# A change to a kernel

A Trainium2 kernel in Tile for eight cores. Each change is traced through the code before it is run; then its result is given, and at the end why.

## The inputs

From the reference program:

~~~python
D_MODEL = 1024
BATCH = 1
SEQ = 1024
DEPTH = 2
N_A_LAYERS = DEPTH // 2
N_B_LAYERS = DEPTH - N_A_LAYERS
A_HEADS = 8
A_HEAD_DIM = 64
A_INNER = A_HEADS * 2 * A_HEAD_DIM
B_HEADS = 16
B_KV_HEADS = 2
B_HEAD_DIM = 64
B_GROUP = B_HEADS // B_KV_HEADS
B_INNER = B_HEADS * B_HEAD_DIM
WINDOW = 128
Q_BLOCK = 128
EPS = 1e-6
ADA_STD = 0.02
kernel_name = "yoco_diffattn_swa_sink_hybrid"
_drawn_inputs = setup_float32
def setup_float32(seed: int = 0) -> dict:
    key = jax.random.key(0)
    ks = iter(jax.random.split(key, 32))
    nrm = lambda shape, std: std * jax.random.normal(next(ks), shape, dtype=jnp.float32)
    gain = lambda shape: 1.0 + nrm(shape, 0.02)
    d = D_MODEL
    kv_width = 2 * B_KV_HEADS * B_HEAD_DIM
    return {
        "x": nrm((BATCH, SEQ, d), 1.0),
        "c": nrm((BATCH, d), 1.0),
        "a_norm_g": gain((N_A_LAYERS, d)),
        "a_ada_w": nrm((N_A_LAYERS, d, 3 * d), ADA_STD),
        "a_ada_b": nrm((N_A_LAYERS, 3 * d), 0.02),
        "a_w_in": nrm((N_A_LAYERS, d, 4 * A_INNER), d ** -0.5),
        "a_q_norm_g": gain((N_A_LAYERS, A_HEAD_DIM)),
        "a_k_norm_g": gain((N_A_LAYERS, A_HEAD_DIM)),
        "a_lambda_q1": nrm((N_A_LAYERS, A_HEAD_DIM), 0.1),
        "a_lambda_k1": nrm((N_A_LAYERS, A_HEAD_DIM), 0.1),
        "a_lambda_q2": nrm((N_A_LAYERS, A_HEAD_DIM), 0.1),
        "a_lambda_k2": nrm((N_A_LAYERS, A_HEAD_DIM), 0.1),
        "a_subln_g": gain((N_A_LAYERS, 2 * A_HEAD_DIM)),
        "a_w_out": nrm((N_A_LAYERS, A_INNER, d), A_INNER ** -0.5),
        "kv_norm_g": gain((d,)),
        "kv_ada_w": nrm((d, 2 * d), ADA_STD),
        "kv_ada_b": nrm((2 * d,), 0.02),
        "w_kv": nrm((d, kv_width), d ** -0.5),
        "kv_k_norm_g": gain((B_HEAD_DIM,)),
        "b_norm_g": gain((N_B_LAYERS, d)),
        "b_ada_w": nrm((N_B_LAYERS, d, 3 * d), ADA_STD),
        "b_ada_b": nrm((N_B_LAYERS, 3 * d), 0.02),
        "b_w_in": nrm((N_B_LAYERS, d, 2 * B_INNER), d ** -0.5),
        "b_q_norm_g": gain((N_B_LAYERS, B_HEAD_DIM)),
        "b_sinks": nrm((N_B_LAYERS, B_HEADS), 0.5),
        "b_w_out": nrm((N_B_LAYERS, B_INNER, d), B_INNER ** -0.5),
    }
def setup_float32(seed=0):
    import zlib
    import numpy as np
    out = dict(_drawn_inputs(seed))
    spreads = {}
    factors = {'a_norm_g': 8.0,
     'a_ada_b': 3.403,
     'a_q_norm_g': 8.0,
     'a_k_norm_g': 8.0,
     'a_lambda_q1': 4.281,
     'a_lambda_k1': 8.0,
     'a_lambda_q2': 8.0,
     'a_subln_g': 8.0,
     'kv_norm_g': 8.0,
     'kv_ada_b': 8.0,
     'kv_k_norm_g': 8.0,
     'b_norm_g': 8.0,
     'b_ada_b': 7.593,
     'b_q_norm_g': 8.0,
     'b_sinks': 6.439}
    for name, (base, spread) in spreads.items():
        noise = np.random.default_rng([zlib.crc32(name.encode()), seed]).standard_normal(out[name].shape)
        drawn = base * np.exp(spread * noise) if base else spread * noise
        out[name] = __import__('jax').numpy.asarray(drawn.astype(out[name].dtype))
    for name, factor in factors.items():
        out[name] = (out[name] * factor).astype(out[name].dtype)
    return out
def setup_inputs():
    return {k: jnp.asarray(v).astype(jnp.bfloat16) for k, v in setup_float32(0).items()}
~~~

## The kernel

This version passes the check below. Parts that the changes do not touch are left out, as marked.

~~~python
from concourse import bass, mybir
from concourse.kernels.custom_comms.mesh import (
    tile_mesh_allgather_device,
    tile_mesh_alltoall_device,
)
from concourse.replica_groups import get_cc_xor_peer_info
F32 = mybir.dt.float32
F16 = mybir.dt.float16
BF = mybir.dt.bfloat16
ALU = mybir.AluOpType
ACT = mybir.ActivationFunctionType
AX = mybir.AxisListType
RG = [list(range(8))]
EPS = 1e-6
ALL = ("core_a", "core_b", "hbm")
def input_shard_spec():
    return {
        "a_ada_w": (None, None, ALL),
        "a_ada_b": (None, ALL),
        "kv_ada_w": (None, ALL),
        "kv_ada_b": (ALL,),
# ... lines 22 to 27 stand in the diff
    pid = nc.partition_id()
    from contextlib import ExitStack
    es = ExitStack()
    with es:
        const = es.enter_context(tc.sbuf_pool(name="const", bufs=1))
        wts = es.enter_context(tc.sbuf_pool(name="wts", bufs=1))
        ps_cm = tc.psum_pool(name="psa", bufs=1)
        ps = ps_cm.__enter__()
# ... lines 36 to 39 left out
        crow = early.tile([8, 128], BF, name="crow")
        x_own = const.tile([128, 1024], BF, name="x_own")
        wada_a = early.tile([128, 8, 384], BF, name="wada_a", tag="wada")
        w_in = wts.tile([128, 8, 512], BF, name="w_in")
# ... lines 44 to 48 left out
        front = tc.manual_schedule(engines={E.SP, E.PE, E.DVE, E.Activation, E.Pool})
        front.__enter__()
        nc.scalar.dma_start(out=crow[:], in_=ins["c"][0, :].rearrange("(a p) -> a p", p=128))
        for k0 in (0, 4):
            nc.sync.dma_start(out=wada_a[:, k0:k0 + 4, :],
# ... lines 54 to 58 left out
        vrow2 = early.tile([21, 128], BF, name="vrow2")
# ... lines 60 to 65 left out
        def load_small(i0, i1):
            for i in range(i0, i1):
                o = sum(n for _, n in smalls[:i])
                nm, n = smalls[i]
# ... lines 70 to 72 left out
        def late_loads(after):
            def ld(out, in_):
                d = nc.sync.dma_start(out=out, in_=in_)
                tc.add_manual_dep(d.ins, after.ins.name, sync_dep, reason="pace loads behind the first exchange")
            wada_b = early.tile([128, 8, 640], BF, name="wada_b", tag="wada")
# ... lines 78 to 80 left out
            for d in [ld_win(2), ld_win(3)]:
                tc.add_manual_dep(d.ins, after.ins.name, sync_dep, reason="pace loads behind the first exchange")
# ... lines 83 to 90 left out
        idf = const.tile([128, 128], F32, name="idf")
# ... lines 92 to 100 left out
        idb = const.tile([128, 128], BF, name="idb")
        nc.vector.tensor_copy(out=idb[:], in_=idf[:])
        idh = const.tile([128, 128], F16, name="idh")
# ... lines 104 to 108 left out
        ones_h = const.tile([128, 128], F16, name="ones_h")
# ... lines 110 to 114 left out
        def rsq(dst, ss, n, width, eps=EPS):
            tmp = const.tile([128, width], F32, name="rsq_tmp", tag=f"rsq{width}", bufs=2)
            nc.gpsimd.tensor_scalar(out=tmp[:], in0=ss, scalar1=1.0 / n, scalar2=eps, op0=ALU.mult, op1=ALU.add)
            return nc.gpsimd.tensor_tensor(out=dst, in0=tmp[:], in1=nh[:, 0:width], op=ALU.pow)
# ... lines 119 to 127 left out
        schl = const.tile([128, 8, 2], F16, name="schl")
# ... lines 129 to 137 left out
        slope = const.tile([128, 1], F32, name="slope")
        flag = const.tile([128, 1], F32, name="flag")
# ... lines 140 to 144 left out
        def columns(rows, n, name):
            vp = ps.tile([128, n], BF, name="vp", tag="tr", bufs=3)
            nc.tensor.transpose(vp[:], rows[0:n, :], idb[0:n, 0:n])
            v = const.tile([128, n], F32, name=name)
            nc.vector.tensor_copy(out=v[:], in_=vp[:])
            return v
        vec = columns(vrow, 11, "vec")
        def gate_diags(vec24, name):
            dg = const.tile([128, 8, 128], F16, name=name, tag="dg")
            for k in range(8):
                nc.scalar.activation(out=dg[:, k, :], in_=idf[:], func=ACT.Copy, scale=vec24[:, 16 + k:17 + k])
            return dg
        def gate_rows(dg, dst, tag, bufs):
            for hf in range(2):
                gp = ps.tile([128, 512], F32, name="gp", tag=tag, bufs=bufs)
                nc.tensor.matmul(gp[:], lhsT=ones_h[:], rhs=dg[:, hf * 4:hf * 4 + 4, :].rearrange("p a b -> p (a b)"),
                                 start=True, stop=True)
                nc.scalar.copy(out=dst[:, hf * 512:(hf + 1) * 512], in_=gp[:])
        gate_a = const.tile([128, 1024], F16, name="gate_a")
        gate_b = const.tile([128, 1024], F16, name="gate_b")
        def ada(w, nv, bias, name, extra=0):
            pt = ps.tile([128, nv, 2], F32, name=f"adaps_{name}", tag="tr", bufs=3)
            for v in range(nv):
                for k in range(8):
                    nc.tensor.matmul(pt[:, v, :], lhsT=w[:, k, v * 128:(v + 1) * 128], rhs=schl[:, k, :],
                                     start=(k == 0), stop=(k == 7))
            mine = const.tile([128, nv + extra], F32, name=f"mine_{name}")
            nc.vector.tensor_reduce(out=mine[:, 0:nv], in_=pt[:], axis=AX.X, op=ALU.add)
            last = nc.vector.tensor_tensor(out=mine[:, 0:nv], in0=mine[:, 0:nv], in1=bias, op=ALU.add)
            ev = const.tile([128, 8, nv + extra], F32, name=f"every_{name}")
            return mine, ev, last
        mA, evA, mA_i = ada(wada_a, 3, vec[:, 8:11], "a", 1)
# ... lines 177 to 182 left out
        xT = const.tile([128, 8, 1024], BF, name="xT")
        with tc.collective(replica_groups=RG, shared_outs=[evA[:], xT[:]], sems=2) as cc:
            n0 = cc.remote_dma_broadcast_einops(evA[:], mA[:], remote_sem=cc.sems[0], repeat="R p f -> S p R f")
            n1 = cc.remote_dma_broadcast_einops(xT[:], xTo[:].rearrange("p a b -> p (a b)"), remote_sem=cc.sems[1],
                                                repeat="R p f -> S p R f")
            cc.wait_inc(cc.sems[0], n0, acquire=[evA[:]])
            cc.wait_inc(cc.sems[1], n1, acquire=[xT[:]])
        load_small(7, 10)
        nd = const.tile([128, 256], F32, name="nd")
# ... lines 192 to 199 left out
        biasA = const.tile([128, 1024], F32, name="biasA")
# ... lines 201 to 205 left out
        adaA = const.tile([128, 24], F32, name="adaA")
        adaA_i = nc.vector.tensor_copy(out=adaA[:].rearrange("p (r f) -> p r f", r=8), in_=evA[:, :, 0:3])
        wada_b, w_oa, w_kv, w_bi = late_loads(adaA_i)
        gs = const.tile([128, 8], F32, name="gs")
        nc.vector.scalar_tensor_tensor(out=gs[:], in0=adaA[:, 8:16], scalar=1.0, in1=vec[:, 0:8],
                                       op0=ALU.add, op1=ALU.mult)
        shl = const.tile([128, 8, 2], F16, name="shl")
        nc.vector.tensor_copy(out=shl[:, :, 0], in_=adaA[:, 0:8])
        nc.vector.tensor_tensor(out=shl[:, :, 1], in0=adaA[:, 0:8], in1=shl[:, :, 0], op=ALU.subtract)
        whi = wts.tile([128, 8, 512], F16, name="whi")
        wlo = wts.tile([128, 8, 256], F16, name="wlo")
        sW = const.tile([128, 512], F32, name="sW")
        srw = const.tile([2, 512], F32, name="srw")
        def shift_mm(c):
            sps = ps.tile([2, 256], F32, name="sps", tag="tr", bufs=3)
# ... lines 221 to 223 left out
        def shift_bc(c):
            sbp = ps.tile([128, 256], F32, name="sbp", tag="tr", bufs=3)
            nc.tensor.matmul(sbp[:], lhsT=ones_f[:], rhs=srw[:, c], start=True, stop=True)
            nc.scalar.copy(out=sW[:, c], in_=sbp[:])
        work_cm = tc.sbuf_pool(name="worka", bufs=1)
        work = work_cm.__enter__()
        qkT = work.tile([128, 4, 1024], F16, name="qkT")
        vz = work.tile([128, 8, 256], F16, name="vz")
# ... lines 232 to 246 stand in the diff
            else:
                pqs[t] = pq = ps.tile([128, 512], F32, name="pq", tag="mm", bufs=1)
            for k in range(8):
                for w in (whi, wlo):
                    nc.tensor.matmul(pq[:, 0:256], lhsT=xT[:, t, k * 128:(k + 1) * 128], rhs=w[:, k, 0:256],
                                     start=(k == 0 and w is whi), stop=(k == 7 and w is wlo))
        def first_vz(t):
# ... lines 254 to 379 stand in the diff
                nc.vector.tensor_scalar(out=whi[:, k, 0:256], in0=w_in[:, k, 0:256], scalar1=gs[:, k:k + 1],
                                        scalar2=None, op0=ALU.mult)
            else:
                nc.scalar.activation(out=whi[:, k, 0:256], in_=w_in[:, k, 0:256], func=ACT.Copy, scale=gs[:, k:k + 1])
            if k == 4:
                nc.vector.tensor_copy(out=srw[:, 0:256], in_=sps_a[:])
            nc.vector.scalar_tensor_tensor(out=wlo[:, k, :], in0=w_in[:, k, 0:256], scalar=gs[:, k:k + 1],
                                           in1=whi[:, k, 0:256], op0=ALU.mult, op1=ALU.subtract)
# ... lines 388 to 394 stand in the diff
                                        scalar2=None, op0=ALU.mult)
            else:
                nc.scalar.activation(out=whi[:, k, 256:512], in_=w_in[:, k, 256:512], func=ACT.Copy,
                                     scale=gs[:, k:k + 1])
        sps_b = shift_mm(slice(256, 512))
        first_vz(0)
        nc.vector.tensor_copy(out=srw[:, 256:512], in_=sps_b[:])
# ... lines 402 to 532 stand in the diff
        nc.vector.tensor_copy(out=bvv[:].rearrange("p (r f) -> p r f", r=8), in_=evB[:, :, 2:5])
        gkv = const.tile([128, 8], F32, name="gkv")
        nc.vector.scalar_tensor_tensor(out=gkv[:], in0=kvv[:, 8:16], scalar=1.0, in1=vec2[:, 0:8],
                                       op0=ALU.add, op1=ALU.mult)
        gb = const.tile([128, 8], F32, name="gb")
        nc.vector.scalar_tensor_tensor(out=gb[:], in0=bvv[:, 8:16], scalar=1.0, in1=vec2[:, 8:16],
                                       op0=ALU.add, op1=ALU.mult)
        work_cm.__exit__(None, None, None)
        early_cm.__exit__(None, None, None)
        ps_cm.__exit__(None, None, None)
        ps = es.enter_context(tc.psum_pool(name="psb", bufs=1, reuse_waits="tile"))
        work = es.enter_context(tc.sbuf_pool(name="workb", bufs=1, reuse_waits="tile"))
        def mm(name, shape=(128, 512)):
            return ps.tile(list(shape), F32, name=name, tag="mm", bufs=3)
        oA = work.tile([128, 8, 128], F16, name="oA")
        tile_mesh_alltoall_device(tc, oA[:], oT[:], "R p S f -> S p R f", replica_groups=RG)
        dgB = gate_diags(bvv, "dgB")
        gate_rows(dgB, gate_b, "tr", 2)
        kprev = work.tile([128, 3, 128], F16, name="kprev")
# ... lines 552 to 555 left out
        wm = ps.tile([128, 512], F32, name="wm2", tag="s", bufs=3)
        for _ in range(6):
            nc.tensor.matmul(wm[:], lhsT=idh[:], rhs=whi[:, 0, :], start=True, stop=True)
        h_tok = work.tile([128, 1024], F32, name="h_tok")
        hss = work.tile([128, 4], F32, name="hss")
        for qd in range(4):
            cs = slice(qd * 256, (qd + 1) * 256)
            hp = mm("hp")
            for r in range(8):
                first = nc.tensor.matmul(hp[:, 0:256], lhsT=oA[:, r, :], rhs=w_oa[:, r, cs], start=(r == 0), stop=(r == 7))
# ... lines 566 to 574 left out
        tc.add_manual_dep(wl.ins, got_oa.ins.name, sync_dep, reason="keep the exchange ahead of the load")
# ... lines 576 to 583 left out
        for hf in range(2):
# ... lines 585 to 589 left out
        for hf in range(2):
            nc.vector.tensor_copy(out=hnT[:, hf * 4:hf * 4 + 4, :], in_=tn[hf][:])
            for m in range(hf * 4, hf * 4 + 4):
                nc.vector.tensor_scalar(out=ukv[:, m, :], in0=hnT[:, m, :], scalar1=gkv[:, m:m + 1],
                                        scalar2=kvv[:, m:m + 1], op0=ALU.mult, op1=ALU.add)
                nc.scalar.activation(out=ub[:, m, :], in_=hnT[:, m, :], func=ACT.Identity, scale=gb[:, m:m + 1],
                                     bias=bvv[:, m:m + 1])
# ... lines 597 to 612 left out
        nc.scalar.copy(out=kcur[:, 2, :], in_=kp[:, 128:256])
# ... lines 614 to 645 left out
        with tc.collective(replica_groups=RG, shared_outs=[kprev[:]], sems=1,
# ... lines 647 to 728 left out
            on = work.tile([128, n, 64], F32, name="on", tag=f"on{n}", bufs=2)
# ... lines 730 to 781 left out
        with tc.collective(replica_groups=RG, shared_outs=[w_bi[:, 0:4, :]], sems=4,
# ... lines 783 to 800 left out
~~~

## The check

Each version is built for the chip and then run in the instruction-level simulator with its race detector on. The run must end, and the outputs must be finite and agree with the reference within bounds. A version can fail by a data race, a semaphore race, a deadlock, NaN or inf, wrong values, a read of memory that it has not written, or a refusal by the build. The simulator fills memory that was never written with NaN and refuses most reads of bytes that still belong to an earlier tile. Tile gives a tile its slot at its first write; tiles of one tag take their slots in the order in which the code first writes them, while other ready work may be reordered; a deadlock over slots is found when the kernel is built. The race detector takes semaphore waits and drains, with what follows from them, as order. Queue order serves between TensorE's matmuls and transposes, except in the row-tile case below; on another engine it does not order a compute instruction's write after an earlier compute instruction's read, whatever the distance. It also counts as data races, when nothing orders them, two engines on one PSUM bank and 32-partition quadrant, reads included; two matmuls from different row tiles of one tiling mode into one bank and quadrant; and two Pool instructions in which different Q7 cores both read or both write the same 16 partitions, the cores being counted from each operand's start partition. A wait on an engine's compute instruction covers its earlier compute instructions. Most reads of SBUF or PSUM bytes last written under another tensor's name are refused, padding included.

## Change 1, to the kernel above

~~~diff
--- before.py
+++ after.py
@@ -22,6 +22,56 @@
         "b_ada_w": (None, None, ALL),
         "b_ada_b": (None, ALL),
     }
+class Plan:
+    LAT = 0.17
+    def __init__(self, bufs, slack=0.15):
+        self.bufs, self.slack, self.ops, self.names, self.group = bufs, slack, [], {}, 0.0
+    def add(self, name, eng, cost, fn, deps=(), alloc=(), free=(), at=0.0, bias=0.0):
+        op = dict(name=name, eng=eng, cost=cost, fn=fn, deps=[d for d in deps if d is not None], alloc=alloc, free=free,
+                  at=at, bias=bias + self.group)
+        self.ops.append(op)
+        self.names[name] = op
+        return name
+    def run(self):
+        tail = {}
+        for op in reversed(self.ops):
+            after = [tail[o["name"]] for o in self.ops if op["name"] in o["deps"]]
+            tail[op["name"]] = op["cost"] + self.LAT + max(after, default=0.0)
+        end, engine, taken, freed, emitted = {}, {}, {}, {}, []
+        left = list(self.ops)
+        while left:
+            ready = []
+            for op in left:
+                if any(d not in end for d in op["deps"]):
+                    continue
+                t = max([op["at"], engine.get(op["eng"], 0.0)] + [
+                    end[d] + (self.LAT if self.names[d]["eng"] != op["eng"] else 0.0) for d in op["deps"]])
+                need = {}
+                for tag, _ in op["alloc"]:
+                    n = len(taken.get(tag, ())) + need.get(tag, 0)
+                    need[tag] = need.get(tag, 0) + 1
+                    if n >= self.bufs[tag]:
+                        old = taken[tag][n - self.bufs[tag]] if n - self.bufs[tag] < len(taken[tag]) else None
+                        if old is None or (tag, old) not in freed:
+                            t = None
+                            break
+                        t = max(t, freed[tag, old] + self.LAT)
+                if t is not None:
+                    ready.append((t, op))
+            assert ready, [o["name"] for o in left]
+            t0, first = min(ready, key=lambda r: r[0])
+            same = [r for r in ready if r[1]["eng"] == first["eng"] and r[0] <= t0 + self.slack]
+            t, op = max(same, key=lambda r: tail[r[1]["name"]] + r[1]["bias"])
+            left.remove(op)
+            end[op["name"]] = engine[op["eng"]] = t + op["cost"]
+            for tag, key in op["alloc"]:
+                taken.setdefault(tag, []).append(key)
+            for tag, key in op["free"]:
+                freed[tag, key] = end[op["name"]]
+            emitted.append((t, len(emitted), op))
+        for t, _, op in sorted(emitted, key=lambda e: e[:2]):
+            op["fn"]()
+        return max(end.values())
 def kernel(tc, ins, outs):
     nc = tc.nc
     out = outs[0]
@@ -232,15 +282,6 @@
         z_sb = work.tile([128, 8, 128], F32, name="z_sb")
         oT = const.tile([128, 8, 128], F16, name="oT")
         pqs = {}
-        def project_mm(t):
-            if t in (1, 3):
-                pq = ps.tile([128, 1024], F32, name="pqs", tag="s", bufs=2)
-            else:
-                pq = ps.tile([128, 512], F32, name="pq", tag="mm", bufs=1)
-            pqs[t] = pq
-            for k in range(8):
-                nc.tensor.matmul(pq[:, 0:512], lhsT=xT[:, t, k * 128:(k + 1) * 128], rhs=whi[:, k, :], start=(k == 0), stop=False)
-                nc.tensor.matmul(pq[:, 0:256], lhsT=xT[:, t, k * 128:(k + 1) * 128], rhs=wlo[:, k, :], start=False, stop=(k == 7))
         def first_qk(t):
             if t:
                 pqs[t] = pq = ps.tile([128, 1024], F32, name="pqs", tag="s", bufs=2)
@@ -254,126 +295,14 @@
             for k in range(8):
                 nc.tensor.matmul(pqs[t][:, 256:512], lhsT=xT[:, t, k * 128:(k + 1) * 128], rhs=whi[:, k, 256:512],
                                  start=(k == 0), stop=(k == 7))
-        blks = {}
-        quv = {}
+        D = {}
         def post1(t):
-            pq = pqs[t]
-            rx = evA[:, t, 3:4]
-            qk = work.tile([128, 256], F32, name="qk", bufs=3)
-            nc.vector.scalar_tensor_tensor(out=qk[:], in0=pq[:, 0:256], scalar=rx, in1=sW[:, 0:256],
+            D["qk", t] = qk = work.tile([128, 256], F32, name="qk", bufs=4)
+            nc.vector.scalar_tensor_tensor(out=qk[:], in0=pqs[t][:, 0:256], scalar=evA[:, t, 3:4], in1=sW[:, 0:256],
                                            op0=ALU.mult, op1=ALU.add)
-            sq = work.tile([128, 256], F32, name="sq", bufs=3)
-            nc.gpsimd.tensor_tensor(out=sq[:], in0=qk[:], in1=qk[:], op=ALU.mult)
-            quv[t] = qk, sq
-        def post1v(t):
-            qk, sq = quv[t]
-            rx = evA[:, t, 3:4]
-            pq = pqs.pop(t)
-            nc.vector.scalar_tensor_tensor(out=vz[:, t, :], in0=pq[:, 256:512], scalar=rx,
-                                           in1=sW[:, 256:512], op0=ALU.mult, op1=ALU.add)
-            th = work.tile([128, 128], F32, name="th", bufs=3)
-            nc.scalar.activation(out=th[:], in_=vz[:, t, 128:256], func=ACT.Tanh, scale=0.5)
-            zz = work.tile([128, 128], F32, name="zz", bufs=3)
-            quv[t] = qk, sq, th, zz
-        def post2(t):
-            qk, sq, th, zz = quv[t]
-            ssq = work.tile([128, 4], F32, name="ssq", bufs=2)
-            nc.vector.tensor_reduce(out=ssq[:], in_=sq[:].rearrange("p (a b) -> p a b", a=4), axis=AX.X, op=ALU.add)
-            rq = work.tile([128, 4], F32, name="rq", bufs=2)
-            rsq(rq[:], ssq[:], 64.0, 4)
-            nc.gpsimd.tensor_tensor(out=zz[:], in0=vz[:, t, 128:256], in1=gsub[:], op=ALU.mult)
-            quv[t] = qk, rq, th, zz
-        def post3(t):
-            qk, rq, th, zz = quv.pop(t)
-            qn = work.tile([128, 256], F32, name="qn", bufs=2)
-            nc.vector.tensor_tensor(out=qn[:, 0:128].rearrange("p (a b) -> p a b", a=2),
-                                    in0=qk[:, 0:128].rearrange("p (a b) -> p a b", a=2),
-                                    in1=rq[:, 0:2].unsqueeze(2).to_broadcast([128, 2, 64]), op=ALU.mult)
-            for s in range(2, 4):
-                c = slice(s * 64, (s + 1) * 64)
-                nc.vector.scalar_tensor_tensor(out=qn[:, c], in0=qk[:, c], scalar=rq[:, s:s + 1], in1=gA[:],
-                                               op0=ALU.mult, op1=ALU.mult)
-            blk = work.tile([128, 4, 128], F16, name="blk", bufs=3)
-            nc.scalar.copy(out=blk[:, 0:2, :].rearrange("p a b -> p (a b)"), in_=qn[:])
-            nc.vector.tensor_tensor(out=blk[:, 2:4, :].rearrange("p a b -> p (a b)"), in0=qn[:],
-                                    in1=blk[:, 0:2, :].rearrange("p a b -> p (a b)"), op=ALU.subtract)
-            blks[t] = blk
-            nc.vector.scalar_tensor_tensor(out=z_sb[:, t, :], in0=th[:], scalar=1.0, in1=zz[:],
-                                           op0=ALU.add, op1=ALU.mult)
-        def project_t(t):
-            tok = slice(t * 128, (t + 1) * 128)
-            blk = blks.pop(t)
-            tq = ps.tile([128, 4, 128], F16, name="tq", tag="tr", bufs=3)
-            for b in range(4):
-                nc.tensor.transpose(tq[:, b, :], blk[:, b, :], idh[:])
-            nc.scalar.copy(out=qkT[:, :, tok], in_=tq[:])
-        def scores(t):
-            tok = slice(t * 128, (t + 1) * 128)
-            L = 128 * (t + 1)
-            sp = [ps.tile([128, 1024], F32, name="sp", tag="s", bufs=2) for _ in range(2)]
-            for c0 in range(0, L, 512):
-                c1 = min(L, c0 + 512)
-                for i, (a, b) in enumerate(((0, 1), (0, 3), (2, 1))):
-                    for s in range(2):
-                        rows = slice(64 * s, 64 * s + 64)
-                        nc.tensor.matmul(sp[s][:, c0:c1], lhsT=qkT[rows, a, tok], rhs=qkT[rows, b, c0:c1],
-                                         start=(i == 0), stop=(i == 2))
-            return sp
-        def soften(t, sp):
-            L = 128 * (t + 1)
-            off = 1024 - L
-            S = [work.tile([128, 1024], F32, name="S", bufs=4) for _ in range(2)]
-            nm = work.tile([128, 2], F32, name="nm", bufs=3)
-            rs = work.tile([128, 2], F32, name="rs", bufs=3)
-            e = []
-            for s in range(2):
-                nc.vector.tensor_tensor_reduce(
-                    out=S[s][:, 0:L], in0=sp[s][:, 0:L], in1=biasA[:, off:1024], scale=-1.0,
-                    scalar=3.0e38, op0=ALU.add, op1=ALU.min, accum_out=nm[:, s:s + 1])
-                ee = work.tile([128, 1024], BF, name="ee", bufs=4)
-                nc.scalar.activation(out=ee[:, 0:L], in_=S[s][:, 0:L], func=ACT.Exp, scale=-1.0,
-                                     bias=nm[:, s:s + 1], accum_out=rs[:, s:s + 1])
-                e.append(ee)
-            return e, rs
-        def weights(e, rs):
-            rc = work.tile([128, 2], F32, name="rc", bufs=3)
-            nc.vector.reciprocal(out=rc[:], in_=rs[:])
-            nc.vector.tensor_tensor(out=rc[:], in0=rc[:], in1=cf[:], op=ALU.mult)
-            dgs = work.tile([128, 2, 128], F16, name="dgs", bufs=3)
-            for s in range(2):
-                nc.vector.tensor_scalar(out=dgs[:, s, :], in0=idh[:], scalar1=rc[:, s:s + 1], scalar2=None, op0=ALU.mult)
-            return e, dgs
-        def attend(t, e, dgs):
-            aT = work.tile([128, 8, 128], BF, name="aT", bufs=3)
-            for b0 in range(0, t + 1, 4):
-                b1 = min(t + 1, b0 + 4)
-                ta = ps.tile([128, 4, 128], F32, name="ta", tag="tr", bufs=3)
-                for b in range(b0, b1):
-                    for s in range(2):
-                        nc.tensor.matmul(ta[:, b - b0, :], lhsT=e[s][:, b * 128:(b + 1) * 128], rhs=dgs[:, s, :],
-                                         start=(s == 0), stop=(s == 1))
-                cp = nc.vector.tensor_copy if t >= 5 and b0 else nc.scalar.copy
-                cp(out=aT[:, b0:b1, :], in_=ta[:, 0:b1 - b0, :])
-            return aT
-        def attend_v(t, aT):
-            po = ps.tile([128, 128], F32, name="po", tag="tr", bufs=3)
-            for b in range(t + 1):
-                nc.tensor.matmul(po[:], lhsT=aT[:, b, :], rhs=vz[:, b, 0:128], start=(b == 0), stop=(b == t))
-            oj = work.tile([128, 128], F32, name="oj", bufs=2)
-            sso = work.tile([128, 1], F32, name="sso", bufs=2)
-            nc.scalar.activation(out=oj[:], in_=po[:], func=ACT.Square, accum_out=sso[:])
-            ro = work.tile([128, 1], F32, name="ro", bufs=2)
-            rsq(ro[:], sso[:], 128.0, 1, epsA[:, 0:1])
-            return po, ro
-        def attend_n(t, po, ro):
-            o2 = work.tile([128, 128], F16, name="o2", bufs=3)
-            nc.vector.scalar_tensor_tensor(out=o2[:], in0=po[:], scalar=ro[:, 0:1], in1=z_sb[:, t, :],
-                                           op0=ALU.mult, op1=ALU.mult)
-            return o2
-        def attend_o(t, o2):
-            to = ps.tile([128, 128], F16, name="to", tag="tr", bufs=3)
-            nc.tensor.transpose(to[:], o2[:], idh[:])
-            nc.scalar.copy(out=oT[:, t, :], in_=to[:])
+        def square(t):
+            D["sq", t] = sq = work.tile([128, 256], F32, name="sq", bufs=2)
+            nc.gpsimd.tensor_tensor(out=sq[:], in0=D["qk", t][:], in1=D["qk", t][:], op=ALU.mult)
         sps_a = shift_mm(slice(0, 256))
         for k in range(8):
             if k % 3 == 2:
@@ -388,7 +317,6 @@
         first_qk(0)
         shift_bc(slice(0, 256))
         first_qk(1)
-        post1(0)
         for k in range(8):
             if k % 2:
                 nc.vector.tensor_scalar(out=whi[:, k, 256:512], in0=w_in[:, k, 256:512], scalar1=gs[:, k:k + 1],
@@ -402,131 +330,296 @@
         first_vz(1)
         shift_bc(slice(256, 512))
         bc = const.tile([128, 656], F32, name="bc")
-        def rows_bc(lo, hi, tag, bufs):
-            bp = ps.tile([128, 512], F32, name="bp", tag=tag, bufs=bufs)
+        def rows_bc(lo, hi):
+            bp = ps.tile([128, 512], F32, name="bp", tag="tr", bufs=3)
             nc.tensor.matmul(bp[:, 0:hi - lo], lhsT=ones_b[0:1, :], rhs=srow[0:1, lo:hi], start=True, stop=True)
-            nc.vector.tensor_copy(out=bc[:, lo:hi], in_=bp[:, 0:hi - lo])
-        rows_bc(0, 512, "s", 2)
+            D["bp", lo] = bp
+        def rows_cp(lo, hi):
+            nc.vector.tensor_copy(out=bc[:, lo:hi], in_=D.pop(("bp", lo))[:, 0:hi - lo])
         gA = const.tile([128, 64], F32, name="gA")
-        nc.vector.scalar_tensor_tensor(out=gA[:], in0=bc[:, 0:64], scalar=0.125, in1=bc[:, 64:128],
-                                       op0=ALU.mult, op1=ALU.mult)
         gsub = const.tile([128, 128], F32, name="gsub")
-        nc.vector.tensor_scalar(out=gsub[:], in0=bc[:, 128:256], scalar1=0.4, scalar2=None, op0=ALU.mult)
-        post1v(0)
-        post2(0)
-        order = [0, 1, 2, 3, 4, 5, 7, 6]
-        st, at, pv, ot = {}, {}, {}, {}
-        def soft(n):
-            st[n] = soften(order[n], st[n])
-        def norms(n):
-            st[n] = weights(*st[n])
-        def diag(n):
-            at[n] = attend(order[n], *st.pop(n))
-        def value(n):
-            pv[n] = attend_v(order[n], at.pop(n))
-        def gated(n):
-            ot[n] = attend_n(order[n], *pv.pop(n))
-        def flip(n):
-            attend_o(order[n], ot.pop(n))
-        def score(n):
-            st[n] = scores(order[n])
-        for j in range(1, 8):
-            if j > 1:
-                project_mm(j)
-            if j > 1:
-                post2(j - 1)
-            if 0 <= j - 4:
-                soft(j - 4)
-            post3(j - 1)
-            if 0 <= j - 4:
-                norms(j - 4)
-            if 0 <= j - 5:
-                value(j - 5)
-            if 0 <= j - 2:
-                project_t(j - 2)
-            if 0 <= j - 6:
-                flip(j - 6)
-            post1(j)
-            post1v(j)
-            if 0 <= j - 5:
-                gated(j - 5)
-            if j == 1:
-                lamt = const.tile([128, 2, 64], F32, name="lamt")
-                nc.vector.tensor_tensor(out=lamt[:], in0=bc[:, 256:384].rearrange("p (a b) -> p a b", a=2),
-                                        in1=bc[:, 384:512].rearrange("p (a b) -> p a b", a=2), op=ALU.mult)
-                lams = const.tile([128, 2], F32, name="lams")
-                nc.vector.tensor_reduce(out=lams[:], in_=lamt[:], axis=AX.X, op=ALU.add)
-                lame = const.tile([128, 2], F32, name="lame")
-                nc.scalar.activation(out=lame[:], in_=lams[:], func=ACT.Exp)
-                lam = const.tile([128, 1], F32, name="lam")
-                nc.vector.scalar_tensor_tensor(out=lam[:], in0=lame[:, 0:1], scalar=0.2, in1=lame[:, 1:2],
-                                               op0=ALU.add, op1=ALU.subtract)
-                lab = const.tile([128, 1], F32, name="lab")
-                nc.vector.scalar_tensor_tensor(out=lab[:], in0=lam[:], scalar=-1.0, in1=lam[:], op0=ALU.mult, op1=ALU.max)
-                nc.vector.tensor_scalar(out=lab[:], in0=lab[:], scalar1=1.0, scalar2=None, op0=ALU.max)
-                cf = const.tile([128, 2], F32, name="cf")
-                nc.vector.reciprocal(out=cf[:, 0:1], in_=lab[:])
-                nc.vector.scalar_tensor_tensor(out=cf[:, 1:2], in0=lam[:], scalar=-1.0, in1=cf[:, 0:1],
+        cf = const.tile([128, 2], F32, name="cf")
+        epsA = const.tile([128, 1], F32, name="epsA")
+        nsink = const.tile([128, 16], F32, name="nsink")
+        gB = const.tile([128, 64], F32, name="gB")
+        sinkb = bc[:, 640:656]
+        def gains():
+            nc.vector.scalar_tensor_tensor(out=gA[:], in0=bc[:, 0:64], scalar=0.125, in1=bc[:, 64:128],
+                                           op0=ALU.mult, op1=ALU.mult)
+            nc.vector.tensor_scalar(out=gsub[:], in0=bc[:, 128:256], scalar1=0.4, scalar2=None, op0=ALU.mult)
+        def lambda1():
+            lamt = const.tile([128, 2, 64], F32, name="lamt")
+            nc.vector.tensor_tensor(out=lamt[:], in0=bc[:, 256:384].rearrange("p (a b) -> p a b", a=2),
+                                    in1=bc[:, 384:512].rearrange("p (a b) -> p a b", a=2), op=ALU.mult)
+            D["lams"] = lams = const.tile([128, 2], F32, name="lams")
+            nc.vector.tensor_reduce(out=lams[:], in_=lamt[:], axis=AX.X, op=ALU.add)
+        def lambda2():
+            D["lame"] = lame = const.tile([128, 2], F32, name="lame")
+            nc.scalar.activation(out=lame[:], in_=D["lams"][:], func=ACT.Exp)
+        def lambda3():
+            lame = D["lame"]
+            lam = const.tile([128, 1], F32, name="lam")
+            nc.vector.scalar_tensor_tensor(out=lam[:], in0=lame[:, 0:1], scalar=0.2, in1=lame[:, 1:2],
+                                           op0=ALU.add, op1=ALU.subtract)
+            lab = const.tile([128, 1], F32, name="lab")
+            nc.vector.scalar_tensor_tensor(out=lab[:], in0=lam[:], scalar=-1.0, in1=lam[:], op0=ALU.mult, op1=ALU.max)
+            nc.vector.tensor_scalar(out=lab[:], in0=lab[:], scalar1=1.0, scalar2=None, op0=ALU.max)
+            nc.vector.reciprocal(out=cf[:, 0:1], in_=lab[:])
+            nc.vector.scalar_tensor_tensor(out=cf[:, 1:2], in0=lam[:], scalar=-1.0, in1=cf[:, 0:1],
+                                           op0=ALU.mult, op1=ALU.mult)
+            nc.vector.scalar_tensor_tensor(out=epsA[:], in0=cf[:, 0:1], scalar=EPS, in1=cf[:, 0:1],
+                                           op0=ALU.mult, op1=ALU.mult)
+        def bias_mul():
+            nc.vector.tensor_scalar(out=biasA[:], in0=biasA[:], scalar1=slope[:, 0:1], scalar2=None, op0=ALU.mult)
+        def later_rows():
+            nc.vector.tensor_scalar(out=nsink[:], in0=sinkb, scalar1=-1.0, scalar2=None, op0=ALU.mult)
+            nc.vector.scalar_tensor_tensor(out=gB[:], in0=bc[:, 512:576], scalar=0.125, in1=bc[:, 576:640],
+                                           op0=ALU.mult, op1=ALU.mult)
+            nc.vector.tensor_scalar(out=nd[:, 0:128], in0=nd[:, 0:128], scalar1=flag[:, 0:1], scalar2=None,
+                                    op0=ALU.add)
+        order = [1, 2, 3, 4, 5, 7, 6, 0]
+        plan = Plan({"tr": 3, "s": 2, "mm": 1, "qk": 4, "sq": 2, "vzp": 3, "ssq": 3, "qn": 2, "blk": 3, "sm": 2,
+                     "ee": 6, "aT": 3, "po": 2, "o2": 8})
+        add = plan.add
+        def project(t):
+            tag = "s" if t in (1, 3) else "mm"
+            def part(k0):
+                if k0 == 0:
+                    if t in (1, 3):
+                        pqs[t] = ps.tile([128, 1024], F32, name="pqs", tag="s", bufs=2)
+                    else:
+                        pqs[t] = ps.tile([128, 512], F32, name="pq", tag="mm", bufs=1)
+                pq = pqs[t]
+                for k in (k0, k0 + 1):
+                    xk = xT[:, t, k * 128:(k + 1) * 128]
+                    nc.tensor.matmul(pq[:, 0:512], lhsT=xk, rhs=whi[:, k, :], start=(k == 0), stop=False)
+                    nc.tensor.matmul(pq[:, 0:256], lhsT=xk, rhs=wlo[:, k, :], start=False, stop=(k == 7))
+            if t >= 2:
+                prev = None
+                for k0 in range(0, 8, 2):
+                    prev = add(f"PM{t}{k0}", "PE", 0.8, lambda k0=k0: part(k0), [prev] if prev else [],
+                               alloc=[(tag, ("pq", t))] if k0 == 0 else ())
+                add(f"P1{t}", "DVE", 0.4, lambda: post1(t), [prev], alloc=[("qk", t)])
+            elif t == 1:
+                prev = None
+                add("P11", "DVE", 0.4, lambda: post1(1), ["PQ1"], alloc=[("qk", 1)])
+            else:
+                prev = None
+                add("P10", "DVE", 0.4, lambda: post1(0), ["PQ0"], alloc=[("qk", 0)])
+            add(f"SQ{t}", "Pool", 0.7, lambda: square(t), [f"P1{t}"], alloc=[("sq", t)])
+            def post1v():
+                nc.vector.scalar_tensor_tensor(out=vz[:, t, :], in0=pqs.pop(t)[:, 256:512], scalar=evA[:, t, 3:4],
+                                               in1=sW[:, 256:512], op0=ALU.mult, op1=ALU.add)
+            add(f"PV1{t}", "DVE", 0.4, post1v, [f"P1{t}", prev or f"PQ{t}"], free=[(tag, ("pq", t))])
+            def tanh():
+                D["th", t] = th = work.tile([128, 128], F32, name="th", bufs=3)
+                nc.scalar.activation(out=th[:], in_=vz[:, t, 128:256], func=ACT.Tanh, scale=0.5)
+            def zmul():
+                D["zz", t] = zz = work.tile([128, 128], F32, name="zz", bufs=3)
+                nc.gpsimd.tensor_tensor(out=zz[:], in0=vz[:, t, 128:256], in1=gsub[:], op=ALU.mult)
+            def zgate():
+                nc.vector.scalar_tensor_tensor(out=z_sb[:, t, :], in0=D.pop(("th", t))[:], scalar=1.0, in1=D.pop(("zz", t))[:],
+                                               op0=ALU.add, op1=ALU.mult)
+            add(f"TH{t}", "ACT", 0.21, tanh, [f"PV1{t}"], alloc=[("vzp", t)])
+            add(f"ZZ{t}", "Pool", 0.38, zmul, [f"TH{t}", "GAIN"])
+            add(f"ZG{t}", "DVE", 0.2, zgate, [f"ZZ{t}"], free=[("vzp", t)])
+            def ssum():
+                D["ssq", t] = ssq = work.tile([128, 4], F32, name="ssq", bufs=3)
+                nc.vector.tensor_reduce(out=ssq[:], in_=D.pop(("sq", t))[:].rearrange("p (a b) -> p a b", a=4), axis=AX.X,
+                                        op=ALU.add)
+            def rsum():
+                D["rq", t] = rq = work.tile([128, 4], F32, name="rq", bufs=3)
+                rsq(rq[:], D.pop(("ssq", t))[:], 64.0, 4)
+            def qnorm():
+                qk, rq = D.pop(("qk", t)), D.pop(("rq", t))
+                D["qn", t] = qn = work.tile([128, 256], F32, name="qn", bufs=2)
+                nc.vector.tensor_tensor(out=qn[:, 0:128].rearrange("p (a b) -> p a b", a=2),
+                                        in0=qk[:, 0:128].rearrange("p (a b) -> p a b", a=2),
+                                        in1=rq[:, 0:2].unsqueeze(2).to_broadcast([128, 2, 64]), op=ALU.mult)
+                for s in range(2, 4):
+                    c = slice(s * 64, (s + 1) * 64)
+                    nc.vector.scalar_tensor_tensor(out=qn[:, c], in0=qk[:, c], scalar=rq[:, s:s + 1], in1=gA[:],
+                                                   op0=ALU.mult, op1=ALU.mult)
+            def hi():
+                D["blk", t] = blk = work.tile([128, 4, 128], F16, name="blk", bufs=3)
+                nc.scalar.copy(out=blk[:, 0:2, :].rearrange("p a b -> p (a b)"), in_=D["qn", t][:])
+            def lo():
+                blk = D["blk", t]
+                nc.vector.tensor_tensor(out=blk[:, 2:4, :].rearrange("p a b -> p (a b)"), in0=D.pop(("qn", t))[:],
+                                        in1=blk[:, 0:2, :].rearrange("p a b -> p (a b)"), op=ALU.subtract)
+            def turn():
+                D["tq", t] = tq = ps.tile([128, 4, 128], F16, name="tq", tag="tr", bufs=3)
+                blk = D.pop(("blk", t))
+                for b in range(4):
+                    nc.tensor.transpose(tq[:, b, :], blk[:, b, :], idh[:])
+            def keep():
+                nc.scalar.copy(out=qkT[:, :, t * 128:(t + 1) * 128], in_=D.pop(("tq", t))[:])
+            add(f"SS{t}", "DVE", 0.34, ssum, [f"SQ{t}"], free=[("sq", t)], alloc=[("ssq", t)])
+            add(f"RQ{t}", "Pool", 1.25, rsum, [f"SS{t}"])
+            add(f"QN{t}", "DVE", 0.6, qnorm, [f"RQ{t}", "GAIN"], free=[("qk", t), ("ssq", t)], alloc=[("qn", t)])
+            add(f"HI{t}", "ACT", 0.31, hi, [f"QN{t}"], alloc=[("blk", t)])
+            add(f"LO{t}", "DVE", 0.34, lo, [f"HI{t}"], free=[("qn", t)])
+            add(f"TU{t}", "PE", 0.3, turn, [f"LO{t}"], alloc=[("tr", ("tq", t))], free=[("blk", t)])
+            add(f"KP{t}", "ACT", 0.48, keep, [f"TU{t}"], free=[("tr", ("tq", t))])
+        def attention(n):
+            t = order[n]
+            L = 128 * (t + 1)
+            tok = slice(t * 128, (t + 1) * 128)
+            st = {}
+            def score(c0):
+                if c0 == 0:
+                    st["sp"] = [ps.tile([128, 1024], F32, name="sp", tag="s", bufs=2) for _ in range(2)]
+                c1 = min(L, c0 + 512)
+                for i, (a, b) in enumerate(((0, 1), (0, 3), (2, 1))):
+                    for s in range(2):
+                        rows = slice(64 * s, 64 * s + 64)
+                        nc.tensor.matmul(st["sp"][s][:, c0:c1], lhsT=qkT[rows, a, tok], rhs=qkT[rows, b, c0:c1],
+                                         start=(i == 0), stop=(i == 2))
+            last = None
+            for c0 in range(0, L, 512):
+                w = min(L - c0, 512)
+                last = add(f"SC{t}{c0}", "PE", 3 * w * 0.00053 + 0.05, lambda c0=c0: score(c0),
+                           [f"KP{b}" for b in range(c0 // 128, (c0 + w) // 128)] + [f"KP{t}"] + ([last] if last else []),
+                           alloc=[("s", (t, 0)), ("s", (t, 1))] if c0 == 0 else ())
+            def soft(s):
+                if s == 0:
+                    st["nm"] = work.tile([128, 2], F32, name="nm", bufs=4)
+                    st["rs"] = work.tile([128, 2], F32, name="rs", bufs=4)
+                st["S", s] = work.tile([128, 1024], F32, name="S", bufs=4)
+                nc.vector.tensor_tensor_reduce(
+                    out=st["S", s][:, 0:L], in0=st["sp"][s][:, 0:L], in1=biasA[:, 1024 - L:1024], scale=-1.0,
+                    scalar=3.0e38, op0=ALU.add, op1=ALU.min, accum_out=st["nm"][:, s:s + 1])
+                st["sp"][s] = None
+            def expo(s):
+                st["e", s] = ee = work.tile([128, 1024], BF, name="ee", bufs=6)
+                nc.scalar.activation(out=ee[:, 0:L], in_=st.pop(("S", s))[:, 0:L], func=ACT.Exp, scale=-1.0,
+                                     bias=st["nm"][:, s:s + 1], accum_out=st["rs"][:, s:s + 1])
+            def weight(s):
+                if s == 0:
+                    st["dgs"] = work.tile([128, 2, 128], F16, name="dgs", bufs=3)
+                rc = work.tile([128, 1], F32, name="rc", bufs=6)
+                nc.vector.reciprocal(out=rc[:], in_=st["rs"][:, s:s + 1])
+                nc.vector.tensor_scalar(out=st["dgs"][:, s, :], in0=idh[:], scalar1=cf[:, s:s + 1],
+                                        scalar2=rc[:, 0:1], op0=ALU.mult, op1=ALU.mult)
+                if s:
+                    del st["rs"], st["nm"]
+            cd, ca = 0.13 + L / 1024, 0.22 + 0.92 * L / 1024
+            for s in range(2):
+                add(f"SF{t}{s}", "DVE", cd, lambda s=s: soft(s), [last, "BIAS"] + ([f"SF{t}0"] if s else []),
+                    free=[("s", (t, s))], alloc=[("sm", t)] if s == 0 else ())
+                add(f"EX{t}{s}", "ACT", ca, lambda s=s: expo(s), [f"SF{t}{s}"] + ([f"EX{t}0"] if s else []),
+                    alloc=[("ee", (t, s))], free=[("sm", t)] if s else ())
+                add(f"WT{t}{s}", "DVE", 0.32, lambda s=s: weight(s), [f"EX{t}{s}", "LAM"] + ([f"WT{t}0"] if s else []))
+            def diag(b0):
+                b1 = min(t + 1, b0 + 4)
+                if b0 == 0:
+                    st["aT"] = work.tile([128, 8, 128], BF, name="aT", bufs=3)
+                st["ta", b0] = ta = ps.tile([128, 4, 128], F32, name="ta", tag="tr", bufs=3)
+                for b in range(b0, b1):
+                    for s in range(2):
+                        nc.tensor.matmul(ta[:, b - b0, :], lhsT=st["e", s][:, b * 128:(b + 1) * 128],
+                                         rhs=st["dgs"][:, s, :], start=(s == 0), stop=(s == 1))
+                if b1 > t:
+                    del st["e", 0], st["e", 1], st["dgs"]
+            def aevac(b0, eng):
+                b1 = min(t + 1, b0 + 4)
+                cp = nc.vector.tensor_copy if eng == "DVE" else nc.scalar.copy
+                cp(out=st["aT"][:, b0:b1, :], in_=st.pop(("ta", b0))[:, 0:b1 - b0, :])
+            ats = []
+            for b0 in range(0, t + 1, 4):
+                nb = min(t + 1, b0 + 4) - b0
+                eng = "DVE" if b0 else "ACT"
+                add(f"DG{t}{b0}", "PE", nb * 0.14, lambda b0=b0: diag(b0), [f"WT{t}1"],
+                    alloc=[("tr", ("ta", t, b0))] + ([("aT", t)] if b0 == 0 else []),
+                    free=[("ee", (t, 0)), ("ee", (t, 1))] if b0 + 4 > t else ())
+                ats.append(add(f"AT{t}{b0}", eng, 0.1 + nb * 0.11, lambda b0=b0, eng=eng: aevac(b0, eng),
+                               [f"DG{t}{b0}"], free=[("tr", ("ta", t, b0))]))
+            def value():
+                st["po"] = po = ps.tile([128, 128], F32, name="po", tag="tr", bufs=3)
+                for b in range(t + 1):
+                    nc.tensor.matmul(po[:], lhsT=st["aT"][:, b, :], rhs=vz[:, b, 0:128], start=(b == 0), stop=(b == t))
+                del st["aT"]
+            def osq():
+                oj = work.tile([128, 128], F32, name="oj", bufs=2)
+                st["sso"] = sso = work.tile([128, 1], F32, name="sso", bufs=3)
+                nc.scalar.activation(out=oj[:], in_=st["po"][:], func=ACT.Square, accum_out=sso[:])
+            def orsq():
+                st["ro"] = ro = work.tile([128, 1], F32, name="ro", bufs=3)
+                rsq(ro[:], st.pop("sso")[:], 128.0, 1, epsA[:, 0:1])
+            def gated():
+                st["o2"] = o2 = work.tile([128, 128], F16, name="o2", bufs=8)
+                nc.vector.scalar_tensor_tensor(out=o2[:], in0=st.pop("po")[:], scalar=st.pop("ro")[:, 0:1], in1=z_sb[:, t, :],
                                                op0=ALU.mult, op1=ALU.mult)
-                epsA = const.tile([128, 1], F32, name="epsA")
-                nc.vector.scalar_tensor_tensor(out=epsA[:], in0=cf[:, 0:1], scalar=EPS, in1=cf[:, 0:1],
-                                               op0=ALU.mult, op1=ALU.mult)
-                nc.vector.tensor_scalar(out=biasA[:], in0=biasA[:], scalar1=slope[:, 0:1], scalar2=None, op0=ALU.mult)
-                dgA = gate_diags(adaA, "dgA")
-            if 0 <= j - 4:
-                diag(j - 4)
-            if 0 <= j - 3:
-                score(j - 3)
-            if j == 3:
-                gate_rows(dgA, gate_a, "tr", 3)
-                rows_bc(512, 656, "tr", 3)
-                sinkb = bc[:, 640:656]
-                nsink = const.tile([128, 16], F32, name="nsink")
-                nc.vector.tensor_scalar(out=nsink[:], in0=sinkb, scalar1=-1.0, scalar2=None, op0=ALU.mult)
-                gB = const.tile([128, 64], F32, name="gB")
-                nc.vector.scalar_tensor_tensor(out=gB[:], in0=bc[:, 512:576], scalar=0.125, in1=bc[:, 576:640],
-                                               op0=ALU.mult, op1=ALU.mult)
-                vec2 = columns(vrow2, 21, "vec2")
-                nc.vector.tensor_scalar(out=nd[:, 0:128], in0=nd[:, 0:128], scalar1=flag[:, 0:1], scalar2=None, op0=ALU.add)
-            if j == 4:
-                mB, evB, _ = ada(wada_b, 5, vec2[:, 16:21], "b")
-            if j == 6:
-                tile_mesh_allgather_device(tc, evB[:], mB[:], "R p f -> S p R f", replica_groups=RG)
-        post2(7)
-        soft(4)
-        project_t(6)
-        score(5)
-        post3(7)
-        norms(4)
-        value(3)
-        flip(2)
-        soft(5)
-        gated(3)
-        diag(4)
-        project_t(7)
-        norms(5)
-        score(6)
-        value(4)
-        flip(3)
-        soft(6)
-        gated(4)
-        diag(5)
-        score(7)
-        soft(7)
-        norms(6)
-        flip(4)
-        value(5)
-        gated(5)
-        diag(6)
-        norms(7)
-        flip(5)
-        value(6)
-        gated(6)
-        diag(7)
-        flip(6)
-        value(7)
-        gated(7)
-        flip(7)
+            def flip():
+                st["to"] = to = ps.tile([128, 128], F16, name="to", tag="tr", bufs=3)
+                nc.tensor.transpose(to[:], st.pop("o2")[:], idh[:])
+            def put():
+                nc.scalar.copy(out=oT[:, t, :], in_=st.pop("to")[:])
+            add(f"VA{t}", "PE", 0.1 + (t + 1) * 0.07, value, ats + [f"PV1{b}" for b in range(t + 1)],
+                alloc=[("tr", ("po", t)), ("po", t)], free=[("aT", t)])
+            add(f"OS{t}", "ACT", 0.27, osq, [f"VA{t}"])
+            add(f"OR{t}", "Pool", 0.85, orsq, [f"OS{t}"])
+            add(f"GT{t}", "DVE", 0.27, gated, [f"OR{t}", f"ZG{t}"], free=[("tr", ("po", t)), ("po", t)], alloc=[("o2", t)])
+            add(f"FL{t}", "PE", 0.1, flip, [f"GT{t}"], alloc=[("tr", ("to", t))], free=[("o2", t)])
+            add(f"PU{t}", "ACT", 0.16, put, [f"FL{t}"], free=[("tr", ("to", t))])
+        add("PQ0", "PE", 0.0, lambda: None, bias=900.0, alloc=[("mm", ("pq", 0))])
+        add("PQ1", "PE", 0.0, lambda: None, bias=900.0, alloc=[("s", ("pq", 1))])
+        add("BC", "PE", 0.3, lambda: rows_bc(0, 512), alloc=[("tr", "bc")], bias=20.0)
+        add("BCC", "DVE", 0.6, lambda: rows_cp(0, 512), ["BC"], free=[("tr", "bc")], bias=20.0)
+        add("GAIN", "DVE", 0.3, gains, ["BCC"])
+        add("LAM1", "DVE", 0.4, lambda1, ["BCC"])
+        add("LAM2", "ACT", 0.15, lambda2, ["LAM1"])
+        add("LAM", "DVE", 1.0, lambda3, ["LAM2"])
+        add("BIAS", "DVE", 0.68, bias_mul)
+        for t in range(8):
+            plan.group = -4.0 * t
+            project(t)
+        for n in range(8):
+            plan.group = -4.0 * n
+            attention(n)
+        plan.group = -40.0
+        def gate_dg(k):
+            if k == 0:
+                D["dgA"] = const.tile([128, 8, 128], F16, name="dgA", tag="dg")
+            nc.scalar.activation(out=D["dgA"][:, k, :], in_=idf[:], func=ACT.Copy, scale=adaA[:, 16 + k:17 + k])
+        def gate_mm(hf):
+            D["gp", hf] = gp = ps.tile([128, 512], F32, name="gp", tag="tr", bufs=3)
+            nc.tensor.matmul(gp[:], lhsT=ones_h[:], rhs=D["dgA"][:, hf * 4:hf * 4 + 4, :].rearrange("p a b -> p (a b)"),
+                             start=True, stop=True)
+        def gate_cp(hf):
+            nc.scalar.copy(out=gate_a[:, hf * 512:(hf + 1) * 512], in_=D.pop(("gp", hf))[:])
+        for k in range(8):
+            add(f"GD{k}", "ACT", 0.29, lambda k=k: gate_dg(k), [f"GD{k - 1}"] if k else [])
+        for hf in range(2):
+            add(f"GM{hf}", "PE", 0.3, lambda hf=hf: gate_mm(hf), ["GD7"], alloc=[("tr", ("gp", hf))])
+            add(f"GC{hf}", "ACT", 0.48, lambda hf=hf: gate_cp(hf), [f"GM{hf}"], free=[("tr", ("gp", hf))])
+        add("BD", "PE", 0.15, lambda: rows_bc(512, 656), at=16.0, alloc=[("tr", "bd")])
+        add("BDC", "DVE", 0.22, lambda: rows_cp(512, 656), ["BD"], free=[("tr", "bd")])
+        add("LATE", "DVE", 0.45, later_rows, ["BDC"])
+        def vec_t():
+            D["vp"] = vp = ps.tile([128, 21], BF, name="vp", tag="tr", bufs=3)
+            nc.tensor.transpose(vp[:], vrow2[0:21, :], idb[0:21, 0:21])
+        vec2 = const.tile([128, 21], F32, name="vec2")
+        add("VT", "PE", 0.1, vec_t, at=16.0, alloc=[("tr", "vt")])
+        add("VC", "DVE", 0.1, lambda: nc.vector.tensor_copy(out=vec2[:], in_=D.pop("vp")[:]), ["VT"], free=[("tr", "vt")])
+        mB = const.tile([128, 5], F32, name="mine_b")
+        evB = const.tile([128, 8, 5], F32, name="every_b")
+        def ada_b(v):
+            if v == 0:
+                D["pt"] = ps.tile([128, 5, 2], F32, name="adaps_b", tag="tr", bufs=3)
+            for k in range(8):
+                nc.tensor.matmul(D["pt"][:, v, :], lhsT=wada_b[:, k, v * 128:(v + 1) * 128], rhs=schl[:, k, :],
+                                 start=(k == 0), stop=(k == 7))
+        def ada_b_out():
+            nc.vector.tensor_reduce(out=mB[:], in_=D.pop("pt")[:], axis=AX.X, op=ALU.add)
+            nc.vector.tensor_tensor(out=mB[:], in0=mB[:], in1=vec2[:, 16:21], op=ALU.add)
+        for v in range(5):
+            add(f"AB{v}", "PE", 0.4, lambda v=v: ada_b(v), [f"AB{v - 1}"] if v else ["VC"], at=16.0,
+                alloc=[("tr", "ab")] if v == 0 else ())
+        add("AO", "DVE", 0.2, ada_b_out, ["AB4", "VC"], free=[("tr", "ab")])
+        add("AG", "Pool", 3.0, lambda: tile_mesh_allgather_device(tc, evB[:], mB[:], "R p f -> S p R f", replica_groups=RG),
+            ["AO"], at=22.0)
+        plan.run()
         kvv = const.tile([128, 16], F32, name="kvv")
         nc.vector.tensor_copy(out=kvv[:].rearrange("p (r f) -> p r f", r=8), in_=evB[:, :, 0:2])
         bvv = const.tile([128, 24], F32, name="bvv")
~~~

### Trace

1. Hunks, in order.
 - `class Plan`: a build-time list scheduler. It computes tails, tracks slot counts per tag, and calls each `fn` in order of planned time.
 - `project_mm` goes. `first_qk` and `first_vz` stay.
 - `post1` to `attend_o` go. `D`, `post1` and `square` replace them; `qk` goes from 3 to 4 buffers, `sq` from 3 to 2.
 - `post1(0)` leaves its early place.
 - `rows_bc` splits into matmul and copy, and moves from tag `s` to `tr`.
 - The `for j` loop and its tail become ops: `project`, `attention`, gates, `BD`, `VT`, `AB`, `AG`. `ee` goes from 4 to 6, `o2` from 3 to 8, and the small tiles grow.
 - PSUM tags stay `tr` 3, `s` 2 (two banks each), `mm` 1: 3 + 4 + 1 = 8 banks.

2. Does `run` raise? `tail[o["name"]]` needs every dependent to be added after its dependency. `PQ0`, `PQ1`, `BC`, `BCC`, `GAIN`, `LAM`, `BIAS` come first, then `project`, then `attention`; `VT` and `VC` precede `AB0`. Names do not collide (`DG70` against `GD0`, `SC4512` against `SC40`). No KeyError arises here.

3. Does emission order keep the slot order? Each tag is allocated by one engine: `tr`, `s`, `mm`, `aT`, `po` by PE; `qk`, `ssq`, `qn`, `sm`, `o2` by DVE; `vzp`, `blk`, `ee` by ACT; `sq` by Pool. Per engine `t` never decreases, and equal times fall back on `len(emitted)`. An alloc takes `max(t, freed[tag, old] + self.LAT)`, so it is emitted after the freeing op. Dependencies likewise end no later than the dependent's `t`.

4. First trips. At t=0 the PE ops `PQ0`, `PQ1`, `BC`, `PM20`, `PM30` can be ready. `bias=900.0` puts `PQ0` and `PQ1` first, matching the tiles already written by `first_qk(0)` (`mm`) and `first_qk(1)` (`s`). Then `PM20` is blocked, since `mm` holds `("pq", 0)` until `PV10`, while `PM30` may take the second `s` slot. `SC10` wants two `s` slots, so it waits for `pq1` and `pq3` to be freed by `PV11` and `PV13`. Neither depends on a score, so no cycle forms.

5. Middle trip, t=4. `SC40` needs `KP0..KP3` and `KP4`; `SC4512` needs `KP4` and `SC40`. `SF40` and `SF41` each free one `s` slot. The next score takes both, so it follows `SF41`, and `SF` pairs stay sequential. `S` has 4 buffers and `sm` 2 pairs: the third pair starts after `EX` of the first pair's second half. That closes `S`.

6. Are the tiles without their own tag bounded? `dgs` has 3 buffers, written by `WT`, last read by the last `DG`. The seventh `ee` needs the first freed, at that same last `DG`, so with `EX` in pair order a fourth `dgs` follows the first's release. `rs` is held alongside `ee` and has 4. `rq` lives within `ssq` (3), `zz` and `th` within `vzp` (3), `sso` and `ro` within `po` (2 against 3 buffers). The Pool order can differ from the DVE order; the `-4.0 * t` bias favours the lower t among ops that are ready together, at `QN` and `ZG` too. No blocked slot shows.

7. Does `diag` delete too early? `if b1 > t: del st["e", 0], st["e", 1], st["dgs"]` runs in `DG74`, which has no dependency on `DG70`. If `DG74` ran first, `diag(0)` would raise. Both wait on `WT71` and one `tr` slot. `DG40` has a longer tail than `DG44` (4 blocks against 1), as for t=5 and 6. At t=7 the tails are equal and `max` keeps the first listed, `DG70`. Only a missing `aT` slot on `DG70` could reverse them; that slot is freed by the `VA` three trips earlier, while each large trip costs about 2 units of DVE and ACT time. Numerically unlikely, though not provable without running the plan.

8. Can `tr` lock? `po` is capped at two of the three slots and is freed by `GT`, whose inputs `OR` and `ZG` use no `tr`. `ab` is taken at `AB0`, after `VC`, and held until `AO`; `AB1..AB4` need nothing but PE. `bc`, `tq`, `ta`, `to`, `gp`, `bd`, `vt` are freed by one copy each. The list always has a ready op.

9. PSUM content. `PM` parts use `start=(k == 0)` once over 512 columns and accumulate afterwards; other tiles interleaved between parts live in other banks. By the Trainium skill's PSUM page, a first matmul clears bits of its own bank only. In `pt`, each `v` group finishes before the next starts, so clearing costs nothing. `P10` is now issued after `first_vz(0)`, which writes columns 256:512 of the same bank: the data in 0:256 stay, since only bits are cleared, and same-bank accesses of two engines are serialized within a tensor.

10. Row tiles: `score` uses `rows = slice(64 * s, 64 * s + 64)` into `st["sp"][s]`, so each row tile has its own banks. Reuse passes through the DVE read in `SF`, which waited for PE. No collision.

11. New operands. `weight` uses `scalar1=cf[:, s:s + 1], scalar2=rc[:, 0:1]`; the vector page wants two pointer scalars to share a dtype, and both are F32. The product is `idh * cf / rs`, as before. Pool ops touch only SBUF: `square`, `zmul`, `rsq`. `gate_cp` and `keep` are ACT reads of PSUM.

12. Writers before readers: `cf` and `epsA` come from `LAM`, before `WT` and so before `OR`; `gA` and `gsub` from `GAIN`, before `QN` and `ZZ`; `biasA` scaled by `BIAS` before `SF`; `bc[:, 512:656]` by `BDC` before `LATE`; `vec2` by `VC` before `AO`. `z_sb` by `ZG` before `GT`. `vz[:, b]` by every `PV1` up to t before `VA`. All `oT` blocks are written by `PU0..PU7` before the alltoall.

13. Closures: `lambda k0=k0`, `s=s`, `b0=b0, eng=eng`, `hf=hf`, `v=v` bind their loop values; `t` and `st` are local per call. No late binding.

14. `AG` is emitted once, at 22 or later, after `AO`, identically on all cores, and before `evB` is read. The exchange order (allgather, then alltoall) is unchanged.

15. Space: `ee` adds 4096 bytes, `o2` 1280, `qk` 1024 and `sq` removes 1024: about 5.4 KiB per partition with the small tiles. `w_bi` and other allocations are left out, so the total cannot be formed; a build refusal stays possible.

16. Forecast: no fault was found that must occur. Remaining risks are SBUF space and the unstated `DG70` before `DG74` order. The riskiest new access is the early freeing of rotating tiles under the new order, closed by `t = max(t, freed[tag, old] + self.LAT)` with emission sorted by `t`. The version is expected to pass.

Verdict before the run: it passes the check (chance of passing: 77 in 100).

### Result

The version passed the check.

## Why change 1 passed

A near version deadlocked:

~~~text
concourse.bass_interp.DeadlockException: Deadlock detected!
Tile pq_416 (needed by I-417, InstMatmult from kernel.py::395) is waiting for a slot of tag 'mm' of pool 'psa' (bufs=1); all of that tag's slots are held by pq_326.
If the tiles on a line above must be live at the same time, raise bufs= for their tag or give some of them another tag.
Core 0, ins I-418, InstMatmult from kernel.py::396 deadlocked waiting for instruction I-417, InstMatmult from kernel.py::395 to start in instruction I-418
Core 0, ins I-419, InstMatmult from kernel.py::395 deadlocked waiting for instruction I-418, InstMatmult from kernel.py::396 to start in instruction I-419
[cut]
~~~

From that version to this one (the hunks that bear on the fault; 12 others are left out):

~~~diff
--- before.py
+++ after.py
@@ -37,5 +37,5 @@
         for op in reversed(self.ops):
             after = [tail[o["name"]] for o in self.ops if op["name"] in o["deps"]]
-            tail[op["name"]] = op["cost"] + self.LAT + max(after, default=0.0) + op["bias"]
+            tail[op["name"]] = op["cost"] + self.LAT + max(after, default=0.0)
         end, engine, taken, freed, emitted = {}, {}, {}, {}, []
         left = list(self.ops)
@@ -62,5 +62,5 @@
             t0, first = min(ready, key=lambda r: r[0])
             same = [r for r in ready if r[1]["eng"] == first["eng"] and r[0] <= t0 + self.slack]
-            t, op = max(same, key=lambda r: tail[r[1]["name"]])
+            t, op = max(same, key=lambda r: tail[r[1]["name"]] + r[1]["bias"])
             left.remove(op)
             end[op["name"]] = engine[op["eng"]] = t + op["cost"]
@@ -409,5 +409,5 @@
             add(f"SQ{t}", "Pool", 0.7, lambda: square(t), [f"P1{t}"], alloc=[("sq", t)])
             def post1v():
-                nc.vector.scalar_tensor_tensor(out=vz[:, t, :], in0=pqs[t][:, 256:512], scalar=evA[:, t, 3:4],
+                nc.vector.scalar_tensor_tensor(out=vz[:, t, :], in0=pqs.pop(t)[:, 256:512], scalar=evA[:, t, 3:4],
                                                in1=sW[:, 256:512], op0=ALU.mult, op1=ALU.add)
             add(f"PV1{t}", "DVE", 0.4, post1v, [f"P1{t}", prev or f"PQ{t}"], free=[(tag, ("pq", t))])
@@ -554,6 +563,6 @@
             add(f"FL{t}", "PE", 0.1, flip, [f"GT{t}"], alloc=[("tr", ("to", t))], free=[("o2", t)])
             add(f"PU{t}", "ACT", 0.16, put, [f"FL{t}"], free=[("tr", ("to", t))])
-        add("PQ0", "PE", 0.0, lambda: None, alloc=[("mm", ("pq", 0))])
-        add("PQ1", "PE", 0.0, lambda: None, alloc=[("s", ("pq", 1))])
+        add("PQ0", "PE", 0.0, lambda: None, bias=900.0, alloc=[("mm", ("pq", 0))])
+        add("PQ1", "PE", 0.0, lambda: None, bias=900.0, alloc=[("s", ("pq", 1))])
         add("BC", "PE", 0.3, lambda: rows_bc(0, 512), alloc=[("tr", "bc")], bias=20.0)
         add("BCC", "DVE", 0.6, lambda: rows_cp(0, 512), ["BC"], free=[("tr", "bc")], bias=20.0)
@@ -564,7 +573,10 @@
         add("BIAS", "DVE", 0.68, bias_mul)
         for t in range(8):
+            plan.group = -4.0 * t
             project(t)
         for n in range(8):
+            plan.group = -4.0 * n
             attention(n)
+        plan.group = -40.0
         def gate_dg(k):
             if k == 0:
~~~

`class Plan` knows only the slots its own ops take. Two PSUM tiles written before it exists still have readers among its ops: `first_qk(0)` fills the single `mm` slot and `first_qk(1)` an `s` slot. The zero-cost ops `PQ0` and `PQ1` record them, so they must be taken first. `bias=900.0`, added at selection by `tail[r[1]["name"]] + r[1]["bias"]`, ensures that; `PM20` is then held until `PV10` frees `mm`.

In the near version both ops lacked the bias. `P10` and `P12` have equal downstream tails, but `PM20` adds four parts of 0.8 + 0.17, 3.88 in all, against 0.17 for `PQ0`. After `BC`, the plan therefore took `PM20` first, thinking `mm` empty. `PQ0` then waited for `PV12`, so `P10` was emitted after `P12` and `PV12`. `pq_416` (likely t=2) needs the slot of `pq_326`; its release needs `P10` and `PV10`, behind DVE work that needs `pq_416`.

The deciding rule, from the code and the message: on an engine that issues in the written order, the readers of a one-slot tag's current tile must come before the readers of its next tile. The group bias (-8 for t=2) would alone also rank `PQ0` above `PM20`; not run.

On a chip. No chip run of this version is shown, and a pass in the simulator leaves that open.

The trace in hindsight. Step 4 decided it: `bias=900.0` puts `PQ0` and `PQ1` first, so `PM20` waits for `PV10`. Step 16 ranked another line as the riskiest closure, though step 4 had the real one.

Step 1 says that `rows_bc` moves from tag `s` to `tr`. Only its 0:512 call moves; the 512:656 call used `tr` already.

Step 15's figure is loose: "about 5.4 KiB per partition with the small tiles". Unpadded, 4096 + 1280 + 1024 - 1024 = 5376 bytes, plus 56 for `ssq`, `rq`, `nm`, `rs`, `sso`, `ro`, is 5432 bytes, 5.30 KiB.

Step 7's `DG70` before `DG74` argument leaned on rough costs, step 8's always-ready claim was not shown, and step 15's total rested on left-out lines. The result settles all three for this build.

To carry over. When a build-time planner takes over pool tags, check that tiles allocated before it that still have readers among its ops are recorded as taken ahead of every op that could claim their slots. Compare the selection keys, since list order alone does not decide.
